# A change to a kernel

A Trainium2 kernel in raw Bass. Each change is traced through the code before it is run; then its result is given, and at the end why.

## The inputs

From the reference program:

~~~python
D_MODEL = 2048
BATCH = 1
SEQ = 256
DEPTH = 1
N_MEM = 256
MEM_HEADS = 4
MEM_HD = 256
BRANCH_WIDTH = 1024
MEM_WIDTH = MEM_HEADS * MEM_HD
HG_HEADS = 8
HG_DK = 128
HG_DV = 128
HG_WIDTH = HG_HEADS * HG_DK
HG_CHUNK = 64
MLA_HEADS = 8
MLA_Q_RANK = 512
MLA_KV_RANK = 512
MLA_NOPE = 128
MLA_ROPE = 64
MLA_V = 128
MLA_QK = MLA_NOPE + MLA_ROPE
MLA_WIDTH = MLA_HEADS * MLA_V
ROPE_THETA = 10000.0
Q_BLOCK = 128
N_BRANCH = 3
D_FF = -(-8 * D_MODEL // (3 * 256)) * 256
ALPHA = (2.0 * DEPTH) ** 0.25
BETA = (8.0 * DEPTH) ** -0.25
LN_EPS = 1e-5
RMS_EPS = 1e-6
IN_SPLITS = (HG_WIDTH, HG_WIDTH, HG_WIDTH, HG_WIDTH, HG_WIDTH,
             MLA_Q_RANK, MLA_KV_RANK, MLA_ROPE, MEM_WIDTH, N_BRANCH * D_MODEL)
IN_WIDTH = sum(IN_SPLITS)
kernel_name = "hybrid_hgrn2_mla_memory_deepnorm_encoder"
_drawn_inputs = setup_inputs
def setup_inputs(seed: int = 0) -> dict:
    key = jax.random.key(seed)
    ks = jax.random.split(key, 24)
    f32 = jnp.float32
    L = DEPTH
    def nrm(k, shape, scale):
        return jax.random.normal(k, shape, f32) * scale
    def gain(k, shape):
        return 1.0 + 0.02 * jax.random.normal(k, shape, f32)
    return {
        "x": nrm(ks[0], (BATCH, SEQ, D_MODEL), 1.0),
        "mem": nrm(ks[1], (BATCH, N_MEM, D_MODEL), 1.0),
        "positions": jnp.tile(jnp.arange(SEQ, dtype=jnp.int32)[None, :], (BATCH, 1)),
        "ln_emb_g": gain(ks[2], (D_MODEL,)),
        "ln_emb_b": nrm(ks[3], (D_MODEL,), 0.02),
        "hgrn_lb_logits": nrm(ks[4], (2, DEPTH + 1, HG_WIDTH), 0.5),
        "w_in": nrm(ks[5], (L, D_MODEL, IN_WIDTH), D_MODEL ** -0.5),
        "hgrn_norm_g": gain(ks[6], (L, HG_DV)),
        "mla_g_cq": gain(ks[7], (L, MLA_Q_RANK)),
        "mla_g_ckv": gain(ks[8], (L, MLA_KV_RANK)),
        "mla_w_uq": nrm(ks[9], (L, MLA_Q_RANK, MLA_HEADS * MLA_QK), MLA_Q_RANK ** -0.5),
        "mla_w_ukv": nrm(ks[10], (L, MLA_KV_RANK, MLA_HEADS * (MLA_NOPE + MLA_V)), MLA_KV_RANK ** -0.5),
        "mem_w_kv": nrm(ks[11], (L, D_MODEL, 2 * MEM_WIDTH), D_MODEL ** -0.5),
        "w_branch": nrm(ks[12], (L, N_BRANCH, BRANCH_WIDTH, D_MODEL), BETA * BRANCH_WIDTH ** -0.5),
        "w_o": nrm(ks[13], (L, D_MODEL, D_MODEL), BETA * D_MODEL ** -0.5),
        "ln1_g": gain(ks[14], (L, D_MODEL)),
        "ln1_b": nrm(ks[15], (L, D_MODEL), 0.02),
        "w_ffn_gate": nrm(ks[16], (L, D_MODEL, D_FF), D_MODEL ** -0.5),
        "w_ffn_up": nrm(ks[17], (L, D_MODEL, D_FF), D_MODEL ** -0.5),
        "w_ffn_down": nrm(ks[18], (L, D_FF, D_MODEL), BETA * D_FF ** -0.5),
        "ln2_g": gain(ks[19], (L, D_MODEL)),
        "ln2_b": nrm(ks[20], (L, D_MODEL), 0.02),
    }
def setup_inputs(seed=0):
    import zlib
    import numpy as np
    out = dict(_drawn_inputs(seed))
    spreads = {}
    factors = {'mem': 3.369,
     'ln_emb_b': 2.709,
     'hgrn_lb_logits': 8.0,
     'hgrn_norm_g': 177.424,
     'mla_g_cq': 8.0,
     'mla_g_ckv': 8.0,
     'mla_w_uq': 3.732,
     'mla_w_ukv': 3.011,
     'mem_w_kv': 3.171,
     'ln1_g': 2.673,
     'ln2_g': 24.731,
     'ln2_b': 24.382,
     'ln1_b': 6.073}
    for name, (base, spread) in spreads.items():
        noise = np.random.default_rng([zlib.crc32(name.encode()), seed]).standard_normal(out[name].shape)
        drawn = base * np.exp(spread * noise) if base else spread * noise
        out[name] = __import__('jax').numpy.asarray(drawn.astype(out[name].dtype))
    for name, factor in factors.items():
        out[name] = (out[name] * factor).astype(out[name].dtype)
    return out
~~~

## The kernel

This version passes the check below. Parts that the changes do not touch are left out, as marked.

~~~python
from contextlib import ExitStack
import numpy as np
import concourse.bass as bass
from concourse import mybir
F32 = mybir.dt.float32
F32R = mybir.dt.float32r
I32 = mybir.dt.int32
ALU = mybir.AluOpType
ACT = mybir.ActivationFunctionType
P = 128
D = 2048
T = 256
TT = T // P
KD = D // P
BW = 1024
NB = BW // P
RANK = 512
KR = RANK // P
HEADS = 8
NOPE, ROPE, VD = 128, 64, 128
# ... lines 21 to 25 left out
ALPHA = 2.0 ** 0.25
LN_EPS, RMS_EPS = 1e-5, 1e-6
MLA_SCALE = float(NOPE + ROPE) ** -0.5
MEM_SCALE = float(MEM_HD) ** -0.5
# ... lines 30 to 33 left out
ROUND = 12582912.0
PHASES = [("mem_k", 8), ("mem_v", 8), ("c_q", 4), ("c_kv", 4), ("f_fw", 8), ("f_bw", 8), ("q_hg", 8), ("i_hg", 8),
          ("uq_nope", 2), ("uq_rope", 1), ("uk", 2), ("uv", 2), ("k_rope", 1), ("q_mem", 8), ("g_hg", 8),
          ("gates", 48), ("branch", 24), ("w_o", 16), ("ffn", 88), ("down", 44)]
FIRST = {}
PIECES = 0
# ... lines 40 to 46 stand in the diff
_g = 0
# ... lines 48 to 54 stand in the diff
STATS_SLOT, NORM_SLOT = 6, 8
CONST_SLOT = 16
LN_SLOT = 11
HG_SLOT, HG_STEPS, PAIRS = FIRST["i_hg"] + 1, 13, 4
HG_END = HG_SLOT + HG_STEPS * PAIRS + 3
ATTN_SLOTS = [FIRST["q_mem"] + 4 + 4 * u for u in range(HEADS)] + [HG_END + 10 + 3 * u for u in range(MEM_HEADS)]
assert ATTN_SLOTS[-1] + 4 < FIRST["branch"]
# ... lines 62 to 67 left out
    def at(self, m):
        assert self.step % m == 0
        return self.c % m
# ... lines 71 to 75 left out
def hg_count(pair, step):
    return 11 * pair + (step if step < 10 else 10)
def encoder_program(nc, stream, mem_t, x, pos, ln_rows, lb_logits, hg_gain, c_gains, inv_freq, identity, level_masks,
# ... lines 79 to 83 left out
    def at(name, kb, shape, dt=F32):
        return nc.alloc_sbuf_tensor_at(name, [P] + shape, dt, offset=base + int(kb * KB))
# ... lines 86 to 88 left out
    act_hi = at("act_hi", 64, [KD, T], F32R)
    act_lo = at("act_lo", 80, [KD, T], F32R)
    ln2_rows = at("ln2_rows", 64, [2, D])
    ident = at("ident", 96, [P])
    masks = at("masks", 96.5, [7, P], I32)
    ones = at("ones", 100, [P])
# ... lines 95 to 97 left out
    small = at("small", 102.5, [256])
    f_fw = at("f_fw", 104, [HEADS, T])
    f_bw = at("f_bw", 112, [HEADS, T])
    q_hg = at("q_hg", 120, [HEADS, T])
    v_hg = at("v_hg", 128, [TT, BW])
# ... lines 103 to 113 left out
    yh_hi = at("yh_hi", 104, [NB, T], F32R)
    yh_lo = at("yh_lo", 112, [NB, T], F32R)
    g_hg = at("g_hg", 128, [HEADS, T])
    q_mem = at("q_mem", 120, [NB, T])
    k_mem = at("k_mem", 128, [NB, T])
    v_mem = at("v_mem", 136, [2, TT, 512])
# ... lines 120 to 126 stand in the diff
    c_lo = at("c_lo", 204, [2 * KR, T], F32R)
    ym_hi = at("ym_hi", 196, [NB, T], F32R)
    ym_lo = at("ym_lo", 204, [NB, T], F32R)
# ... lines 130 to 137 stand in the diff
    mem_raw = at("mem_raw", 164, [KD, T])
    mem_hi = at("mem_hi", 180, [KD, T], F32R)
    mem_lo = at("mem_lo", 196, [KD, T], F32R)
    h_tok = at("h_tok", 104, [TT, D])
    ln0_rows = at("ln0_rows", 120, [2, D])
    gate = at("gate", 176, [3, TT, 512])
    merged = at("merged", 120, [2, TT, 512])
    product = at("product", 128, [TT, 512])
    z = at("z", 196, [TT, D])
# ... lines 147 to 149 left out
    silu = at("silu", 212, [TT, 512])
    ff = at("ff", 216, [TT, 512])
    def cols(a, b):
        return small[:, a:b]
    lbl = small[:, 0:32].rearrange("p (d l h) -> p d l h", d=2, l=2)
    lb = small[:, 32:48].rearrange("p (d h) -> p d h", d=2)
    lb_rest = small[:, 48:64].rearrange("p (d h) -> p d h", d=2)
    lb_max = small[:, 64:80].rearrange("p (d h) -> p d h", d=2)
    hgain = cols(80, 81)
    invf = cols(81, 82)
    cgain = cols(84, 84 + 2 * KR)
    rope_sign = cols(92, 93)
    head_rows = cols(93, 95)
    mv = small[:, 96:100].rearrange("p (t k) -> p t k", t=2)
    rstd = cols(100, 102)
# ... lines 165 to 170 stand in the diff
        side = [ctx.enter_context(nc.psum_tensor(f"side{i}", [P, 512], F32)) for i in range(4)]
        def sem(name):
            return ctx.enter_context(nc.semaphore(name))
        raw_full = [sem(f"raw_full{i}") for i in range(4)]
        h_ready = sem("h_ready")
        l_ready = sem("l_ready")
        piece_used = sem("piece_used")
        pair_free = [sem(f"pair_free{i}") for i in range(2)]
# ... lines 179 to 184 left out
        const_in = sem("const_in")
        ident_in = sem("ident_in")
        ones_set = sem("ones_set")
# ... lines 188 to 193 left out
        turned = sem("turned")
        turned_h = sem("turned_h")
        turned_l = sem("turned_l")
        f_done = sem("f_done")
        lb_diff = sem("lb_diff")
        lb_exp = sem("lb_exp")
# ... lines 200 to 209 stand in the diff
        swapped = sem("swapped")
        rope_turned = sem("rope_turned")
        k_rotated = sem("k_rotated")
        kz_done = sem("kz_done")
        hg_made = sem("hg_made")
        hg_packed_q = sem("hg_packed_q")
# ... lines 216 to 252 left out
        def turn_bank(b, k0):
            if k0 and b >= 6:
                return side[b - 6][:]
            if k0 and b >= 4:
                return pair[(GROUP["w_o"] + 3) % 2][:, b - 4, :]
            return side[b % 4][:]
        def unit_at(n, later):
            return ATTN_SLOTS.index(n - later) if n - later in ATTN_SLOTS else None
        def wait_taken(eng, g):
            g = g if isinstance(g, Nth) else Nth(g)
            eng.wait_ge(pair_free[g.at(2)], g.over(2) + 1)
# ... lines 264 to 267 left out
        def _(sp):
            def phase(name, pattern, **sizes):
                return stream[FIRST[name]:FIRST[name] + dict(PHASES)[name]].rearrange(pattern, **sizes)
            def columns_of_two(n):
                half = 4 * 256
                for name in TWO_BY_256:
                    j = n.c - FIRST[name]
                    if 0 <= j < dict(PHASES)[name]:
# ... lines 276 to 281 stand in the diff
                        else:
                            c, m, q = j // 8, j // 4 % 2, j % 4
                            src = phase(name, "(c h m f) p e -> m f c p h e", h=2, m=2, f=2)[m, q // 2]
                            src = src[c] if n.i is None else src[bass.ds(n.i, 1)].rearrange("o p h e -> p (o h) e")
                        return src[:, :, q % 2 * half:(q % 2 + 1) * half]
            def load(n):
# ... lines 288 to 290 left out
                if part is None:
                    src, dst = stream[n.c] if n.i is None else stream[bass.ds(n.value(), 1)]\
                        .rearrange("o p c -> p (o c)"), raw[:, n.at(4), :]
                else:
                    src, dst = part, raw[:, n.at(4), :].rearrange("p (h c) -> p h c", h=2)
# ... lines 296 to 302 stand in the diff
                    a += 4 * rounds
                for n in range(a, b):
                    load(Nth(n))
            def gain_and_bias(dst, row, r, done):
                sp.dma_start(dst[:, r, :], ln_rows[row + r:row + r + 1, :].to_broadcast([P, D])).then_inc(done, 16)
            for c in range(8):
                two = slice(2 * c, 2 * c + 2)
# ... lines 310 to 315 left out
            for t in range(TT):
# ... lines 317 to 322 left out
            sp.dma_start(ident[:], identity).then_inc(ident_in, 16)
            loads(10, 12)
            sp.dma_start(masks[:], level_masks).then_inc(const_in, 16)
            sp.dma_start(small[:, 0:32], lb_logits).then_inc(const_in, 16)
            sp.dma_start(hgain, hg_gain).then_inc(const_in, 16)
            sp.dma_start(invf, inv_freq).then_inc(const_in, 16)
            sp.dma_start(cgain, c_gains).then_inc(const_in, 16)
            sp.dma_start(cols(92, 95), head_mask).then_inc(const_in, 16)
            sp.dma_start(cos[:].bitcast(I32), pos.to_broadcast([P, T])).then_inc(const_in, 16)
            loads(12, 20)
            sp.wait_ge(h_done, 8)
            for t in range(TT):
# ... lines 335 to 348 left out
            first = FIRST["branch"]
            loads(HG_END + 13, first)
            for k in range(12):
# ... lines 352 to 358 left out
                if k >= 3:
                    wait_taken(sp, GROUP["branch"] + k - 3)
# ... lines 361 to 363 left out
            first = FIRST["w_o"]
# ... lines 365 to 376 left out
            with sp.Fori(0, 11) as i:
                for j in range(8):
                    load(Nth(FIRST["ffn"] + j, i, 8))
# ... lines 380 to 385 left out
            for t in range(TT):
                for c in range(4):
                    part = slice(c * 512, (c + 1) * 512)
                    sp.wait_ge(out_rows, 4 * t + c + 1)
                    sp.dma_start(out[t * P:(t + 1) * P, part], z[:, t, part]).then_inc(out_done, 16)
            sp.wait_ge(out_done, 16 * 4 * TT)
        @block.gpsimd
        def _(pool):
            pool.memset(ones[:], 1.0).then_inc(ones_set, 1)
            def hg_pack_k(p, s):
# ... lines 396 to 401 left out
                if s == 11:
                    pool.wait_ge(hg_taken, hg_count(p, 9) + 1)
                    o = q_hg[:, 2 * p:2 * p + 2, :]
                    pool.tensor_tensor(dst, o, o, ALU.mult).then_inc(hg_packed_k, 1)
# ... lines 406 to 409 left out
                if s == 0:
                    pool.tensor_tensor(dst, pre_c[:], pre_d[:], ALU.add).then_inc(hg_packed_k, 1)
                    return
                w = 1 << (s - 1)
                for hand, src in ((0, pre_c), (1, pre_d)):
                    last = pool.tensor_copy(
# ... lines 416 to 428 stand in the diff
                    hg_pack_k(*now)
        @block.scalar
        def _(act):
            steps = [0]
            def chain(ins):
                steps[0] += 1
                ins.then_inc(act_step, 1)
                act.wait_ge(act_step, steps[0])
            def split_hi(n):
                act.wait_ge(raw_full[n.at(4)], (Nth(n.c // 4, n.i, n.step // 4).value() + 1) * 16)
                act.activation(weight_hi[:, n.at(4), :], raw[:, n.at(4), :], ACT.Copy).then_inc(h_ready, 1)
            def ended(n):
                act.wait_ge(piece_used, n.value() if isinstance(n, Nth) else n)
            def spill_group(n, g, unit, token_major=False):
                ended(n)
                for j in range(2 if token_major else 1):
# ... lines 445 to 447 left out
                    if token_major:
                        src = pair[g % 2][:, j, :]
                        dst = spill[:, w % 4, :]
                    else:
                        src = pair[g % 2][:, :, 0:T]
                        dst = spill[:, w % 4, :].rearrange("p (b t) -> p b t", b=2)
                    ins = act.activation(dst, src, ACT.Copy)
                    if j == (1 if token_major else 0):
                        ins.then_inc(pair_free[g % 2], 1)
                        wait_taken(act, g)
                    else:
                        chain(ins)
                    act.dma_start(scratch[w], spill[:, w % 4, :]).then_inc(spilled[w % 4], 16)
            def take(n, g, dst, func, columns=T):
                ended(n)
                act.activation(dst, pair[g % 2][:, :, 0:columns], func).then_inc(pair_free[g % 2], 1)
            for c in range(8):
                two = slice(2 * c, 2 * c + 2)
                act.wait_ge(mem_in[c], 16)
                act.activation(mem_hi[:, two, :], mem_raw[:, two, :], ACT.Copy).then_inc(mem_h, 1)
# ... lines 468 to 476 left out
            def root(k):
                act.wait_ge(var_ready, k + 1)
                r = rstd[:, k % 2:k % 2 + 1]
                act.activation(r, r, ACT.Sqrt).then_inc(root_ready, 1)
            def turned_part(b, k0):
                act.wait_ge(turned, k0 + b + 1)
                t, k = b // 4, 4 * (b % 4)
                act.activation(act_hi[:, k:k + 4, t * P:(t + 1) * P],
                               turn_bank(b, k0).rearrange("p (k t) -> p k t", k=4), ACT.Copy).then_inc(turned_h, 1)
            def load_table(func):
                act.activation(spare, hgain, func)
            def slot(n):
# ... lines 489 to 491 left out
                if n == CONST_SLOT:
                    act.wait_ge(lb_diff, 1)
                    act.activation(small[:, 0:32], small[:, 0:32], ACT.Exp).then_inc(lb_exp, 1)
# ... lines 495 to 501 left out
                for name, unit, count in (("mem_k", U_KM, 8), ("q_mem", U_QM, 8), ("g_hg", U_G, 8)):
                    j = n - FIRST[name]
                    if 2 <= j <= count and j % 2 == 0:
                        if name == "q_mem" and j == 2:
                            act.wait_ge(kz_done, 1)
                        spill_group(n, GROUP[name] + j // 2 - 1, unit + j // 2 - 1)
                j = n - FIRST["mem_v"]
                if j in (4, 8):
                    spill_group(n, GROUP["mem_v"] + j // 4 - 1, U_VM + 2 * (j // 4 - 1), True)
                j = n - FIRST["gates"]
                if 4 <= j <= 44 and j % 4 == 0:
                    spill_group(n, GROUP["gates"] + j // 4 - 1, U_GATES + 2 * (j // 4 - 1), True)
                for name, dst, func in (("f_fw", f_fw, ACT.Sigmoid), ("f_bw", f_bw, ACT.Sigmoid),
                                        ("q_hg", q_hg, ACT.Silu)):
                    j = n - FIRST[name]
                    if 2 <= j <= 8 and j % 2 == 0:
                        if name == "f_fw" and j == 2:
                            act.wait_ge(h_saved, 32)
                            act.wait_ge(turned, 8)
                        take(n, GROUP[name] + j // 2 - 1, dst[:, j - 2:j, :], func)
                j = n - FIRST["i_hg"]
# ... lines 523 to 539 stand in the diff
                        for b in range(2):
                            two = 2 * (j - 1) + b
                            take(n, GROUP[name] + two, dst[:, 2 * two:2 * two + 2, :], ACT.Copy)
                if n == FIRST["uq_rope"] + 1:
                    for w in range(4):
                        act.wait_ge(spilled[w], 16 * 2)
                    for b in range(2):
                        take(n, GROUP["uq_rope"] + b, rope_x[:, 2 * b:2 * b + 2, :], ACT.Copy)
# ... lines 548 to 550 left out
                if 1 <= j <= 2:
                    take(n, GROUP["uv"] + j - 1, v_mla[:, :, (j - 1) * 512:j * 512], ACT.Copy, 512)
                if n == FIRST["k_rope"] + 1:
                    act.wait_ge(q_rotated, 1)
                    ended(n)
                    g = GROUP["k_rope"]
                    act.activation(rope_x[:, 0, :], pair[g % 2][:, 0, 0:T], ACT.Copy).then_inc(pair_free[g % 2], 1)
# ... lines 558 to 560 left out
                if now and now[1] <= 8:
# ... lines 562 to 566 left out
                    if s == 0:
                        last = act.activation(q_hat[:, k % 2], q_hg[:, 2 * p:2 * p + 2, :], ACT.Copy)
                    else:
                        w = 1 << (s - 1)
                        for hand, src in ((0, pre_b), (1, pre_a)):
                            last = act.activation(
                                q_hat[:, k % 2].rearrange("p h (b e c) -> p (h b) e c", e=2, c=w)[:, :, hand, :],
                                src[:].rearrange("p h (b e c) -> p (h b) e c", e=2, c=w)[:, :, hand, :], ACT.Copy)
                    last.then_inc(hg_packed_q, 1)
                now = hg_at(n, 3)
                if now and now[1] == 11:
                    act.wait_ge(hg_taken, hg_count(*now) + 1)
                    act.activation(hg_rs[:], hg_rs[:], ACT.Sqrt).then_inc(hg_root, 1)
                if n == HG_END + 2:
                    act.wait_ge(g_back, 16)
                    act.activation(g_hg[:], g_hg[:], ACT.Sigmoid).then_inc(g_open, 1)
                if n == HG_END + 4:
                    act.wait_ge(hg_gated, 1)
                    act.activation(yh_hi[:], q_hg[:], ACT.Copy).then_inc(yh_h, 1)
                attention(n)
            def attention(n):
                u = unit_at(n, 1)
                if u is not None:
# ... lines 590 to 592 left out
                    scale = MLA_SCALE if u < HEADS else MEM_SCALE
                    for t in range(TT):
                        last = act.activation(prob[:, t, :], side[2][:, t * T:(t + 1) * T], ACT.Exp,
                                              bias=row_max[:, t:t + 1], scale=scale,
                                              accum_out=row_sum[:, t:t + 1])
                    last.then_inc(exped, 1)
# ... lines 599 to 606 left out
                if u is not None:
                    act.wait_ge(valued, u + 1)
                    if u < HEADS:
                        act.activation(ym_hi[:, u, :], side[3][:, 0:T], ACT.Copy).then_inc(y_h, 1)
# ... lines 611 to 650 left out
            def turned_ff(c):
                for t in range(TT):
                    act.wait_ge(ff_turned, c * 2 + (t + 1))
                    act.activation(ff_hi[:, bass.ds(c * 4, 4), t * P:(t + 1) * P],
                                   side[t][:].rearrange("p (k t) -> p k t", k=4), ACT.Copy).then_inc(ff_h, 1)
            def ffn_columns(i, first):
# ... lines 657 to 660 left out
                for j in range(8):
# ... lines 662 to 664 left out
                    if j == 3:
                        ended(nth(n + 4))
                        wait_taken(act, Nth(g - 1) if first else Nth(g - 1, i, 2))
                        act.activation(silu[:], pair[g % 2][:], ACT.Silu).then_inc(pair_free[g % 2], 1)
# ... lines 669 to 680 left out
        def _(dve):
            steps = [0]
            def chain(ins):
                steps[0] += 1
                ins.then_inc(dve_step, 1)
                dve.wait_ge(dve_step, steps[0])
            def split_lo(n):
                dve.wait_ge(h_ready, (n + 1).value())
                dve.tensor_tensor(weight_lo[:, n.at(4), :], raw[:, n.at(4), :], weight_hi[:, n.at(4), :].bitcast(F32),
                                  ALU.subtract).then_inc(l_ready, 1)
# ... lines 691 to 700 left out
            def row_stats(k, last):
# ... lines 702 to 704 left out
                dve.tensor_scalar(rstd[:, t:t + 1], mv[:, t, 1:2], LN_EPS, None, ALU.add).then_inc(var_ready, 1)
# ... lines 706 to 709 left out
            def norm_part(t, c, src, rows, done):
# ... lines 711 to 714 left out
                dve.scalar_tensor_tensor(out=v, in0=v, scalar=rstd[:, t:t + 1], in1=rows[:, 1, part], op0=ALU.mult,
                                         op1=ALU.add).then_inc(done, 1)
# ... lines 717 to 723 left out
            def lower_bounds(first):
                if first:
                    dve.wait_ge(const_in, 16 * 7)
                    chain(dve.tensor_tensor(lb_max, lbl[:, :, 0, :], lbl[:, :, 1, :], ALU.max))
                    for layer in range(2):
                        ins = dve.tensor_tensor(lbl[:, :, layer, :], lbl[:, :, layer, :], lb_max, ALU.subtract)
                    ins.then_inc(lb_diff, 1)
# ... lines 731 to 736 left out
            def angles():
# ... lines 738 to 747 left out
                dve.tensor_scalar(turns, turns, -1.0, float(np.pi / 2), ALU.mult, ALU.add).then_inc(angle, 1)
            def rotate(dst, blocks, k):
# ... lines 750 to 753 left out
                dve.tensor_tensor(other, other, s, ALU.mult).then_inc(rope_turned, 1)
                dve.wait_ge(rope_turned, k + 1)
                return dve.scalar_tensor_tensor(out=dst, in0=other, scalar=rope_sign, in1=x, op0=ALU.mult, op1=ALU.add)
            def hg_make(p, s):
# ... lines 758 to 764 left out
                if s == 0:
                    if p == 0:
                        for g in (2, 3):
                            wait_taken(dve, GROUP["q_hg"] + g)
# ... lines 769 to 772 left out
                    dve.tensor_tensor(pre_b[:], q_hg[:, hs, :], f_bw[:, hs, :], ALU.mult).then_inc(hg_made, 1)
# ... lines 774 to 779 left out
                def totals(tot, f):
                    if s == 2:
                        return f[:, hs, :].rearrange("p h (b e) -> p (h b) e", e=2)
                    at_ = 2 * T - 4 * T // w
# ... lines 784 to 787 left out
                for a, hand, tot, f in ((pre_a, 1, tot_fw, f_fw), (pre_b, 0, tot_bw, f_bw),
                                        (pre_c, 0, tot_fw, f_fw), (pre_d, 1, tot_bw, f_bw)):
                    by = totals(tot, f)[:, :, 1 - hand:2 - hand].to_broadcast([P, 2 * n, w])
                    last = dve.tensor_tensor(blocks(a, hand), blocks(a, hand), by, ALU.mult)
                if s < 8:
                    at_ = 2 * T - 4 * T // (2 * w)
                    for tot, f in ((tot_fw, f_fw), (tot_bw, f_bw)):
                        pairs = totals(tot, f)
                        flat = tot[:].rearrange("p h t -> p (h t)")
                        last = dve.tensor_tensor(flat[:, at_:at_ + 2 * n], pairs[:, :, 0], pairs[:, :, 1], ALU.mult)
                last.then_inc(hg_made, 1)
            def hg_take(p, s):
# ... lines 800 to 802 left out
                bank = side[k % 2]
# ... lines 804 to 809 left out
                elif s <= 7:
                    mask = masks[:, s - 1:s, :].to_broadcast([P, 4, P])
                    dve.copy_predicated(att[:].rearrange("p h m t -> p (h m) t"), mask,
                                        bank[:].rearrange("p (b t) -> p b t", b=4)).then_inc(hg_taken, 1)
# ... lines 814 to 818 left out
                else:
                    dve.tensor_scalar(hg_rs[:], bank[:].rearrange("p (h t) -> p h t", h=2), 1.0 / P, RMS_EPS, ALU.mult,
                                      ALU.add).then_inc(hg_taken, 1)
# ... lines 822 to 827 left out
            def attention(n):
                u = unit_at(n, 1)
                if u is not None:
# ... lines 831 to 834 left out
                    scale = MLA_SCALE if u < HEADS else MEM_SCALE
                    dve.tensor_scalar(row_max, row_max, -scale, None, ALU.mult).then_inc(maxed, 1)
                u = unit_at(n, 2)
                if u is not None:
                    dve.wait_ge(exped, u + 1)
                    chain(dve.reciprocal(row_sum, row_sum))
                    for t in range(TT):
                        last = dve.tensor_scalar(prob[:, t, :], prob[:, t, :], row_sum[:, t:t + 1], None, ALU.mult)
                    last.then_inc(p_done, 1)
            def attention_lo(n):
                u = unit_at(n, 4)
                if u is not None:
# ... lines 847 to 850 left out
                    else:
                        b = 2 * (u - HEADS)
                        dve.tensor_tensor(yc_lo[:, b:b + 2, :], side[3][:].rearrange("p (k t) -> p k t", k=2),
                                          yc_hi[:, b:b + 2, :].bitcast(F32), ALU.subtract).then_inc(y_l, 1)
            def slot(n):
# ... lines 856 to 866 left out
                if n in (STATS_SLOT, STATS_SLOT + 1):
                    t = n - STATS_SLOT
                    dve.wait_ge(x_in[t], 16)
                    for c in range(4):
                        last = part_stats(t, c, h_tok)
                    row_stats(t, last)
# ... lines 873 to 887 left out
                for d, (name, f) in enumerate((("f_fw", f_fw), ("f_bw", f_bw))):
                    j = n - FIRST[name]
                    if 2 <= j <= 8 and j % 2 == 0:
                        wait_taken(dve, GROUP[name] + j // 2 - 1)
                        for h in (j - 2, j - 1):
                            last = dve.tensor_scalar(f[:, h, :], f[:, h, :], lb_rest[:, d, h:h + 1], lb[:, d, h:h + 1],
# ... lines 894 to 915 stand in the diff
                    dve.wait_ge(trig, 2)
                    rotate(q_rope[:], 4, 0).then_inc(q_rotated, 1)
                if n == FIRST["k_rope"] + 2:
                    wait_taken(dve, GROUP["k_rope"])
                    rotate(rope_x[:, 1:2, :], 1, 1).then_inc(k_rotated, 1)
                    dve.wait_ge(k_rotated, 1)
                    for h in range(2):
                        last = dve.tensor_scalar(k_rope[:, h, :], rope_x[:, 1, :], head_rows[:, h:h + 1], None, ALU.mult)
                    last.then_inc(kz_done, 1)
                if n == HG_END + 3:
                    dve.wait_ge(g_open, 1)
                    dve.wait_ge(hg_normed, 4)
                    dve.tensor_tensor(q_hg[:], q_hg[:], g_hg[:], ALU.mult).then_inc(hg_gated, 1)
                if n == HG_END + 5:
                    dve.wait_ge(yh_h, 1)
                    dve.tensor_tensor(yh_lo[:], q_hg[:], yh_hi[:].bitcast(F32), ALU.subtract).then_inc(yh_l, 1)
                attention_lo(n)
            for n in range(1, FIRST["branch"]):
                slot(n)
            n = FIRST["branch"]
            split_lo(Nth(n + LOOK))
            g0 = GROUP["branch"]
            def lo_of_merged(c):
                for t in range(TT):
                    dve.wait_ge(merged_h, 2 * c + t + 1)
                    hi = act_hi[:, 4 * c:4 * c + 4, t * P:(t + 1) * P]
                    dve.tensor_tensor(act_lo[:, 4 * c:4 * c + 4, t * P:(t + 1) * P],
                                      side[(2 * c + t) % 4][:].rearrange("p (k t) -> p k t", k=4), hi.bitcast(F32),
                                      ALU.subtract).then_inc(merged_l, 1)
            for k in range(12):
# ... lines 946 to 955 left out
                dve.tensor_tensor(dst, pair[group % 2][:], gate[:, k % 3], ALU.mult).then_inc(pair_free[group % 2], 1)
                wait_taken(dve, group)
                if b:
                    dve.tensor_tensor(acc, acc, product[:], ALU.add).then_inc(merge_part if b == 1 else merged_sum, 1)
# ... lines 960 to 962 left out
            def residual(g, c):
                zc = z[:, :, c * 512:(c + 1) * 512]
                dve.scalar_tensor_tensor(out=zc, in0=zc, scalar=ALPHA, in1=pair[g % 2][:], op0=ALU.mult, op1=ALU.add)\
                   .then_inc(pair_free[g % 2], 1)
                wait_taken(dve, g)
                for t in range(TT):
                    last = part_stats(t, c, z)
                return last
            def last_residual(g, k):
                t = k % 2
                zc = z[:, t, 3 * 512:4 * 512]
                ins = dve.scalar_tensor_tensor(out=zc, in0=zc, scalar=ALPHA, in1=pair[g % 2][:, t, :], op0=ALU.mult,
# ... lines 975 to 977 left out
                else:
                    ins.then_inc(pair_free[g % 2], 1)
# ... lines 980 to 1011 left out
            def lo_of_ff(c):
                for t in range(TT):
                    dve.wait_ge(ff_h, c * 2 + (t + 1))
                    dst = bass.ds(c * 4, 4)
                    dve.tensor_tensor(ff_lo[:, dst, t * P:(t + 1) * P],
                                      side[t][:].rearrange("p (k t) -> p k t", k=4),
                                      ff_hi[:, dst, t * P:(t + 1) * P].bitcast(F32), ALU.subtract).then_inc(ff_l, 1)
            def ffn_columns(i, first):
# ... lines 1020 to 1027 left out
                wait_taken(dve, Nth(g) if first else Nth(g, i, 2))
                dve.tensor_tensor(ff[:], pair[(g + 1) % 2][:], silu[:], ALU.mult).then_inc(pair_free[(g + 1) % 2], 1)
# ... lines 1030 to 1053 left out
        def _(pe):
# ... lines 1055 to 1060 left out
            def features(n, out, width, column, kts, k0, hi, lo, first, last, parts=None):
                w_hi = weight_hi[:, n.at(4), :].rearrange("p (k c) -> p k c", c=width)
                w_lo = weight_lo[:, n.at(4), :].rearrange("p (k c) -> p k c", c=width)
                for k in range(kts):
# ... lines 1065 to 1070 left out
                    mm = pe.matmul(out, w_lo[:, k, f], hi[:, a, :], start=False, stop=last and k == kts - 1)
                return mm
            def tokens(n, g, k0, hi, lo, first, last, tiles=(0, 1)):
# ... lines 1074 to 1078 left out
                for t in tiles:
                    out = pair[g % 2][:, t, :].rearrange("p (h c) -> p h c", h=2)
                    for k in range(4):
# ... lines 1082 to 1084 left out
                        mm = pe.matmul(out, lo[:, k0 + k, tok], w_hi[:, k, :], start=False, stop=last and k == 3)
                return mm
            def f_piece(n, g, half, hi, lo, halves=2, parts=None, between=None):
# ... lines 1088 to 1090 left out
                for b in range(2):
                    mm = features(n, pair[g.at(2)][:, b, 0:T], 256, b * P, 8, 8 * half, hi, lo, half == 0,
# ... lines 1093 to 1095 left out
                mm.then_inc(piece_used, 1)
            def t_piece(n, g, quarter, quarters, hi, lo, between=None):
# ... lines 1098 to 1100 left out
                first, last = quarter == 0, quarter == quarters - 1
                if between:
                    tokens(n, g, 4 * quarter, hi, lo, first, last, (0,))
                    between()
                    mm = tokens(n, g, 4 * quarter, hi, lo, first, last, (1,))
                else:
                    mm = tokens(n, g, 4 * quarter, hi, lo, first, last)
                mm.then_inc(piece_used, 1)
            def tile_by_tile(n, g, count, quarters, hi, lo, between=None):
                for t in range(TT):
                    for q in range(quarters - count, quarters):
                        m = n - quarters + q
                        mm = tokens(Nth(m), g, 4 * q, hi, lo, q == 0, q == quarters - 1, (t,))
                        if t == 1:
                            mm.then_inc(piece_used, 1)
                            if between:
                                between(q)
                    if t == 0:
                        mm.then_inc(tile_summed, 1)
            def four_blocks(n, g, hi, lo, k0):
                begin(n)
                for b in range(4):
                    if b % 2 == 0:
                        begin_group(g + b // 2)
                    mm = features(n, pair[(g + b // 2) % 2][:, b % 2, 0:T], 512, b * P, 4, k0, hi, lo, True, True)
                mm.then_inc(piece_used, 1)
            def turn(b, src, k0, rows):
# ... lines 1128 to 1135 left out
                for j in range(4):
                    mm = pe.transpose(turn_bank(b, k0)[:, j * P:(j + 1) * P], src[:, t, (k + j) * P:(k + j + 1) * P],
                                      ident[:])
                mm.then_inc(turned, 1)
            def hg_multiply(p, s):
# ... lines 1141 to 1143 left out
                bank = side[k % 2]
                if k >= 2:
                    pe.wait_ge(hg_taken, k - 1)
                if s <= 8:
                    pe.wait_ge(hg_packed_q, 9 * p + s + 1)
                    pe.wait_ge(hg_packed_k, 10 * p + s + 1)
                    for h in range(2):
                        for m in range(TT):
                            keys = m if s < 8 else 1 - m
                            mm = pe.matmul(bank[:, (2 * h + m) * P:(2 * h + m + 1) * P],
                                           k_hat[:, k % 2, h, keys * P:(keys + 1) * P],
                                           q_hat[:, k % 2, h, m * P:(m + 1) * P], start=True, stop=True)
                elif s == 9:
                    pe.wait_ge(hg_taken, k)
                    for h in range(2):
                        for m in range(TT):
                            o = bank[:, (2 * h + m) * P:(2 * h + m + 1) * P]
                            v = slice((2 * p + h) * VD, (2 * p + h + 1) * VD)
                            pe.matmul(o, v_hg[:, m, v], att[:, h, m, :], start=True, stop=False)
                            mm = pe.matmul(o, v_hg[:, 1 - m, v], att_x[:, h, m, :], start=False, stop=True)
                else:
                    pe.wait_ge(hg_packed_k, 10 * (p + 1))
                    mm = pe.matmul(bank[:], ones[:], k_hat[:, k % 2].rearrange("p h t -> p (h t)"), start=True,
                                   stop=True)
                mm.then_inc(hg_mult, 1)
            def attention(n):
                u = unit_at(n, 2)
                if u is not None:
# ... lines 1172 to 1174 left out
                    for k in range(2):
                        for t in range(TT):
                            at_ = k * T + t * P
                            mm = pe.transpose(side[3][:, at_:at_ + P], prob[:, t, k * P:(k + 1) * P], ident[:])
                    mm.then_inc(p_turned, 1)
                u = unit_at(n, 3)
                if u is not None:
                    pe.wait_ge(pt_done, u + 1)
                    if u < HEADS:
                        for k in range(2):
                            mm = pe.matmul(side[3][:, 0:T], v_mla[:, k, u * VD:(u + 1) * VD], prob_t[:, k, :],
                                           start=k == 0, stop=k == 1)
                    else:
                        for b in range(2):
                            f = (2 * (u - HEADS) + b) * P
                            for k in range(2):
                                mm = pe.matmul(side[3][:, b * T:(b + 1) * T],
                                               v_mem[:, f // 512, k, f % 512:f % 512 + P], prob_t[:, k, :],
                                               start=k == 0, stop=k == 1)
                    mm.then_inc(valued, 1)
                u = unit_at(n, 0)
# ... lines 1196 to 1202 stand in the diff
                        pe.wait_ge(mem_back, 48)
                    for t in range(TT):
                        out, tok = side[2][:, t * T:(t + 1) * T], slice(t * P, (t + 1) * P)
                        if u < HEADS:
                            pe.matmul(out, q_nope[:, u, tok], k_nope[:, u, :], start=True, stop=False)
                            mm = pe.matmul(out, q_rope[:, u // 2, tok], k_rope[:, u % 2, :], start=False, stop=True)
                        else:
                            for j in range(2):
                                b = 2 * (u - HEADS) + j
                                mm = pe.matmul(out, q_mem[:, b, tok], k_mem[:, b, :], start=j == 0, stop=j == 1)
                    mm.then_inc(scored, 1)
            def after(n):
                if LN_SLOT <= n < LN_SLOT + 4:
# ... lines 1216 to 1229 stand in the diff
                attention(n)
            def f_phase(name, count, hi, lo):
                for j in range(count):
                    n = FIRST[name] + j
                    parts = mem_l if name == "mem_k" and j < 2 else None
                    f_piece(Nth(n), Nth(GROUP[name] + j // 2), j % 2, hi, lo, parts=parts)
                    after(n)
            def t_phase(name, count, quarters, hi, lo):
                for j in range(count):
                    n = FIRST[name] + j
                    t_piece(Nth(n), GROUP[name] + j // quarters, j % quarters, quarters, hi, lo)
                    after(n)
# ... lines 1242 to 1249 stand in the diff
            f_piece(Nth(FIRST["f_fw"] + 2), Nth(GROUP["f_fw"] + 1), 0, act_hi, act_lo)
            f_piece(Nth(FIRST["f_fw"] + 3), Nth(GROUP["f_fw"] + 1), 1, act_hi, act_lo)
            with pe.Fori(0, 5) as i:
                for j in range(4):
                    f_piece(Nth(FIRST["f_fw"] + 4 + j, i, 4), Nth(GROUP["f_fw"] + 2 + j // 2, i, 2), j % 2, act_hi,
                            act_lo)
            t_phase("i_hg", 8, 4, act_hi, act_lo)
            for name, c in (("uq_nope", 0), ("uq_rope", 0), ("uk", 1)):
                pe.wait_ge(c_lo_done, c + 1)
                for j in range(GROUPS[name] // 2):
                    n = FIRST[name] + j
                    four_blocks(Nth(n), GROUP[name] + 2 * j, c_hi, c_lo, KR * c)
                    after(n)
            for j in range(2):
                n = FIRST["uv"] + j
                begin_group(GROUP["uv"] + j)
                tokens(Nth(n), GROUP["uv"] + j, KR, c_hi, c_lo, True, True).then_inc(piece_used, 1)
                after(n)
# ... lines 1268 to 1270 left out
            features(n, pair[GROUP["k_rope"] % 2][:, 0, 0:T], P, 0, KD, 0, act_hi, act_lo, True, True)\
                .then_inc(piece_used, 1)
            after(n.c)
            f_phase("q_mem", 8, act_hi, act_lo)
            f_phase("g_hg", 8, act_hi, act_lo)
            t_phase("gates", 48, 4, act_hi, act_lo)
            pe.wait_ge(yh_l, 1)
            pe.wait_ge(y_l, UNITS_ATTN)
            def turn_tokens(src, bank):
                for j in range(4):
                    mm = pe.transpose(bank[:, j * P:(j + 1) * P], src[:, j * P:(j + 1) * P], ident[:])
                return mm
            def turn_merged(c):
                pe.wait_ge(merged_sum, c + 1)
                for t in range(TT):
                    if c >= 2:
                        pe.wait_ge(merged_l, 2 * c + t - 3)
                    turn_tokens(merged[:, c % 2, t, :], side[(2 * c + t) % 4]).then_inc(m_turned, 1)
# ... lines 1289 to 1311 left out
            def turn_ff(c):
                pe.wait_ge(pair_free[(GROUP["ffn"] + 1) % 2], Nth(GROUP["ffn"] + 1).over(2) + 1 + c)
                for t in range(TT):
                    turn_tokens(ff[:, t, :], side[t]).then_inc(ff_turned, 1)
# ... lines 1316 to 1338 left out
    at, begin = 0, {}
# ... lines 1340 to 1424 left out
~~~

## The check

Each version is built for the chip and then run in the instruction-level simulator with its race detector on. The run must end, and the outputs must be finite and agree with the reference within bounds. A version can fail by a data race, a semaphore race, a deadlock, NaN or inf, wrong values, a read of memory that it has not written, or a refusal by the build. The simulator fills memory that was never written with NaN and refuses most reads of bytes that still belong to an earlier tile.

## Change 1, to the kernel above

~~~diff
--- before.py
+++ after.py
@@ -40,7 +40,7 @@
 for _name, _count in PHASES:
     FIRST[_name] = PIECES
     PIECES += _count
-GROUPS = {"mem_k": 4, "mem_v": 2, "q_mem": 4, "g_hg": 4, "f_fw": 4, "f_bw": 4, "q_hg": 4, "i_hg": 2, "c_q": 2, "c_kv": 2,
+GROUPS = {"mem_k": 4, "mem_v": 2, "q_mem": 4, "g_hg": 4, "f_fw": 4, "f_bw": 4, "q_hg": 4, "i_hg": 2, "c_q": 1, "c_kv": 1,
           "uq_nope": 4, "uq_rope": 2, "uk": 4, "uv": 2, "k_rope": 1, "gates": 12, "branch": 12, "w_o": 4, "ffn": 22,
           "down": 4}
 GROUP = {}
@@ -48,7 +48,7 @@
 for _name, _count in PHASES:
     GROUP[_name] = _g
     _g += GROUPS[_name]
-TWO_BY_256 = ("gates", "branch", "ffn")
+TWO_BY_256 = ("c_q", "c_kv", "gates", "branch", "ffn")
 U_KM, U_VM, U_QM, U_G, U_GATES = 0, 4, 8, 12, 16
 LOOK = 2
 UNITS = U_GATES + 24
@@ -120,7 +120,7 @@
     q_nope = at("q_nope", 160, [HEADS, T])
     q_rope = at("q_rope", 168, [4, T])
     k_nope = at("k_nope", 172, [HEADS, T])
-    c_raw = at("c_raw", 180, [2 * KR, T])
+    c_tok = at("c_tok", 180, [2, TT, RANK])
     k_rope = at("k_rope", 180, [2, T])
     v_mla = at("v_mla", 188, [TT, BW])
     c_hi = at("c_hi", 196, [2 * KR, T], F32R)
@@ -130,8 +130,7 @@
     yc_hi = at("yc_hi", 160, [NB, T], F32R)
     yc_lo = at("yc_lo", 168, [NB, T], F32R)
     spill = at("spill", 212, [4, 512])
-    c_sq = at("c_sq", 136, [KR, T])
-    c_rs = at("c_rs", 140, [T])
+    c_sq = at("c_sq", 136, [RANK])
     rope_x = at("rope_x", 212, [4, T])
     rope_swapped = at("rope_swapped", 216, [4, T])
     prob = at("prob", 220, [2, T])
@@ -165,6 +164,7 @@
     row_max = cols(104, 106)
     row_sum = cols(106, 108)
     spare = cols(108, 109)
+    c_ss = small[:, 110:114].rearrange("p (j t) -> p j t", j=2)
     stats = small[:, 128:176].rearrange("p (t c k) -> p t c k", t=2, c=4)
     with ExitStack() as ctx:
         pair = [ctx.enter_context(nc.psum_tensor(f"pair{i}", [P, 2, 512], F32)) for i in range(2)]
@@ -200,10 +200,11 @@
         angle = sem("angle")
         trig = sem("trig")
         c_squared = sem("c_squared")
-        c_summed = sem("c_summed")
         c_var = sem("c_var")
         c_root = sem("c_root")
+        c_inverse = sem("c_inverse")
         c_scaled = sem("c_scaled")
+        c_turned = sem("c_turned")
         c_hi_done = sem("c_hi_done")
         c_lo_done = sem("c_lo_done")
         q_rotated = sem("q_rotated")
@@ -276,6 +277,9 @@
                         if name == "gates":
                             c, b, q = j // 12, j // 4 % 3, j % 4
                             src = phase(name, "(c h b f) p e -> c b f p h e", h=2, b=3, f=2)[c, b, q // 2]
+                        elif name in ("c_q", "c_kv"):
+                            q = j
+                            src = phase(name, "(h f) p e -> f p h e", h=2)[q // 2]
                         elif name == "branch":
                             c, b, q = j // 6, j // 2 % 3, j % 2
                             src = phase(name, "(c h b) p e -> c b p h e", h=2, b=3)[c, b]
@@ -296,7 +300,7 @@
                 sp.dma_start(dst, src).then_inc(raw_full[n.at(4)], 16)
             def loads(a, b):
                 rounds = (b - a) // 4
-                if rounds > 1 and b <= FIRST["gates"]:
+                if rounds > 1 and (b <= FIRST["c_q"] or FIRST["f_fw"] <= a and b <= FIRST["gates"]):
                     with sp.Fori(0, rounds) as i:
                         for j in range(4):
                             load(Nth(a + j, i, 4))
@@ -416,13 +420,6 @@
                         dst.rearrange("p h (b e c) -> p (h b) e c", e=2, c=w)[:, :, hand, :],
                         src[:].rearrange("p h (b e c) -> p (h b) e c", e=2, c=w)[:, :, hand, :])
                 last.then_inc(hg_packed_k, 1)
-            for j in range(2):
-                for g in range(2):
-                    wait_taken(pool, GROUP["c_q"] + 2 * j + g)
-                if j:
-                    pool.wait_ge(c_summed, j)
-                c = c_raw[:, KR * j:KR * (j + 1), :]
-                pool.tensor_tensor(c_sq[:], c, c, ALU.mult).then_inc(c_squared, 1)
             for n in range(HG_SLOT, HG_END + 1):
                 now = hg_at(n, 0)
                 if now:
@@ -523,17 +520,28 @@
                 if j in (4, 8):
                     c = j // 4 - 1
                     take(n, GROUP["i_hg"] + c, v_hg[:, :, c * 512:(c + 1) * 512], ACT.Copy, 512)
-                j = n - FIRST["c_q"]
-                if 2 <= j <= 8 and j % 2 == 0:
-                    take(n, GROUP["c_q"] + j // 2 - 1, c_raw[:, j - 2:j, :], ACT.Copy)
                 for j in range(2):
-                    if n == FIRST["c_q"] + 5 + 4 * j:
+                    first, bank = FIRST["c_q"] + 4 * j, pair[(GROUP["c_q"] + j) % 2]
+                    if n == first + 4:
+                        ended(n)
+                        for t in range(TT):
+                            ins = act.activation(c_sq[:], bank[:, t, :], ACT.Square, accum_out=c_ss[:, j, t:t + 1])
+                            if t == 0:
+                                chain(ins)
+                        ins.then_inc(c_squared, 1)
                         act.wait_ge(c_var, j + 1)
-                        act.activation(c_rs[:], c_rs[:], ACT.Sqrt).then_inc(c_root, 1)
-                    if n == FIRST["c_q"] + 6 + 4 * j:
-                        act.wait_ge(c_scaled, j + 1)
-                        act.activation(c_hi[:, KR * j:KR * (j + 1), :], c_raw[:, KR * j:KR * (j + 1), :], ACT.Copy)\
-                           .then_inc(c_hi_done, 1)
+                        act.activation(c_ss[:, j, :], c_ss[:, j, :], ACT.Sqrt).then_inc(c_root, 1)
+                    if n == first + 5:
+                        act.wait_ge(c_inverse, j + 1)
+                        for t in range(TT):
+                            act.activation(c_tok[:, j, t, :], bank[:, t, :], ACT.Copy, scale=c_ss[:, j, t:t + 1])\
+                               .then_inc(c_scaled if t == 0 else pair_free[(GROUP["c_q"] + j) % 2], 1)
+                    if n == first + 6:
+                        act.wait_ge(c_turned, j + 1)
+                        act.wait_ge(const_in, 16 * 7)
+                        for k in range(KR):
+                            act.activation(c_hi[:, KR * j + k, :], side[2 + k // 2][:, k % 2 * T:(k % 2 + 1) * T],
+                                           ACT.Copy, scale=cgain[:, KR * j + k:KR * j + k + 1]).then_inc(c_hi_done, 1)
                 for name, dst in (("uq_nope", q_nope), ("uk", k_nope)):
                     j = n - FIRST[name]
                     if 1 <= j <= 2:
@@ -894,22 +902,22 @@
                                                      ALU.mult, ALU.add)
                         last.then_inc(f_done, 1)
                 for j in range(2):
-                    if n == FIRST["c_q"] + 5 + 4 * j:
-                        dve.wait_ge(c_summed, j + 1)
-                        dve.tensor_scalar(c_rs[:], side[2][:, 0:T], 1.0 / RANK, RMS_EPS, ALU.mult, ALU.add)\
+                    first = FIRST["c_q"] + 4 * j
+                    if n == first + 4:
+                        dve.wait_ge(c_squared, j + 1)
+                        dve.tensor_scalar(c_ss[:, j, :], c_ss[:, j, :], 1.0 / RANK, RMS_EPS, ALU.mult, ALU.add)\
                            .then_inc(c_var, 1)
-                    if n == FIRST["c_q"] + 6 + 4 * j:
                         dve.wait_ge(c_root, j + 1)
-                        chain(dve.reciprocal(c_rs[:], c_rs[:]))
-                        for b in range(KR * j, KR * (j + 1)):
-                            last = dve.scalar_tensor_tensor(out=c_raw[:, b, :], in0=c_raw[:, b, :],
-                                                            scalar=cgain[:, b:b + 1], in1=c_rs[:],
-                                                            op0=ALU.mult, op1=ALU.mult)
-                        last.then_inc(c_scaled, 1)
-                        s = slice(KR * j, KR * (j + 1))
-                        dve.wait_ge(c_hi_done, j + 1)
-                        dve.tensor_tensor(c_lo[:, s, :], c_raw[:, s, :], c_hi[:, s, :].bitcast(F32), ALU.subtract)\
-                           .then_inc(c_lo_done, 1)
+                        dve.reciprocal(c_ss[:, j, :], c_ss[:, j, :]).then_inc(c_inverse, 1)
+                    if n == first + 6:
+                        for k in range(KR):
+                            b = KR * j + k
+                            dve.wait_ge(c_hi_done, KR * j + 2 * (k // 2) + 2)
+                            last = dve.scalar_tensor_tensor(out=c_lo[:, b, :],
+                                                            in0=side[2 + k // 2][:, k % 2 * T:(k % 2 + 1) * T],
+                                                            scalar=cgain[:, b:b + 1], in1=c_hi[:, b, :].bitcast(F32),
+                                                            op0=ALU.mult, op1=ALU.subtract)
+                        last.then_inc(c_lo_done, 1)
                 if n == FIRST["uq_rope"] + 2:
                     for b in range(2):
                         wait_taken(dve, GROUP["uq_rope"] + b)
@@ -1196,7 +1204,7 @@
                 if u is not None:
                     if u == 0:
                         pe.wait_ge(kz_done, 1)
-                        pe.wait_ge(c_var, 2)
+                        pe.wait_ge(c_lo_done, 2)
                     else:
                         pe.wait_ge(exped, u)
                     if u == HEADS:
@@ -1216,14 +1224,17 @@
                     for b in (2 * (n - LN_SLOT), 2 * (n - LN_SLOT) + 1):
                         turn(b, h_tok, 0, h_done)
                 for j in range(2):
-                    if n == FIRST["c_q"] + 4 + 4 * j:
-                        pe.wait_ge(ones_set, 1)
-                        pe.wait_ge(c_squared, j + 1)
+                    if n == FIRST["c_q"] + 5 + 4 * j:
+                        pe.wait_ge(c_scaled, j + 1)
+                        wait_taken(pe, GROUP["c_q"] + j)
                         if j:
-                            pe.wait_ge(c_var, j)
-                        for b in range(KR):
-                            mm = pe.matmul(side[2][:, 0:T], ones[:], c_sq[:, b, :], start=b == 0, stop=b == KR - 1)
-                        mm.then_inc(c_summed, 1)
+                            pe.wait_ge(c_lo_done, j)
+                        for k in range(KR):
+                            for t in range(TT):
+                                at_ = k % 2 * T + t * P
+                                mm = pe.transpose(side[2 + k // 2][:, at_:at_ + P], c_tok[:, j, t, k * P:(k + 1) * P],
+                                                  ident[:])
+                        mm.then_inc(c_turned, 1)
                 now = hg_at(n, 1)
                 if now:
                     hg_multiply(*now)
@@ -1242,8 +1253,9 @@
             f_phase("mem_k", 8, mem_hi, mem_lo)
             t_phase("mem_v", 8, 4, mem_hi, mem_lo)
             pe.wait_ge(turned_l, 8)
-            f_phase("c_q", 4, act_hi, act_lo)
-            f_phase("c_kv", 4, act_hi, act_lo)
+            t_phase("c_q", 4, 4, act_hi, act_lo)
+            t_phase("c_kv", 4, 4, act_hi, act_lo)
+            pe.wait_ge(ones_set, 1)
             f_piece(Nth(FIRST["f_fw"]), Nth(GROUP["f_fw"]), 0, act_hi, act_lo)
             after(FIRST["f_fw"])
             f_piece(Nth(FIRST["f_fw"] + 1), Nth(GROUP["f_fw"]), 1, act_hi, act_lo)
~~~

### Trace

1. Hunks in order.
- `GROUPS`: c_q and c_kv go from 2 groups to 1 each. `TWO_BY_256` gains both names.
- `c_raw` becomes `c_tok` [2, TT, 512] at 180 KB. `c_sq` shrinks to [512] at 136, and `c_rs` goes.
- `c_ss` is added at small columns 110 to 113.
- Semaphores: `c_summed` is removed; `c_inverse` and `c_turned` are added.
- `columns_of_two` gets a c_q/c_kv source, and `loads` rolls its loop under a narrower condition.
- Pool: the squaring loop is removed.
- ACT: Square with accumulator, Sqrt, scaled copy to `c_tok`, then four copies from side[2] and side[3] to `c_hi`.
- DVE: variance, reciprocal, then `c_lo` from the side banks.
- PE attention: `c_var` becomes `c_lo_done`.
- PE `after`: the ones-matmul at slots +4, +8 becomes transposes at slots +5, +9.
- PE phases: `t_phase` for both names, plus a wait on `ones_set`.

2. Numbering. `PHASES` gives mem_k 0, mem_v 8, c_q 16, c_kv 20, f_fw 24, f_bw 32. Groups are mem_k 0-3, mem_v 4-5, c_q 6, c_kv 7, f_fw 8-11. Before, f_fw began at 10, so all later groups drop by two and keep their parity. c_q accumulates in pair[0], c_kv in pair[1], and f_fw begins in pair[0] again.

3. Loads. For c_q, `"(h f) p e -> f p h e"` with h=2 over 4 pieces gives f=2. Trips q=0..3 index f=0,0,1,1 and take column halves 0,1,0,1, all in range. `loads(12, 20)` has two rounds; b=20 exceeds 16 and a=12 is below 24, so it is unrolled. The new branch has no `n.i` form, and any range starting below 24 and ending beyond 16 is unrolled. That is consistent for the printed call. The calls between 20 and the later phases are left out.

4. Space. `c_tok` is 2*2*512*4 = 8192 bytes, 180 to 188 KB. It overlaps `mem_hi` (180 to 196), whose last reader is piece 15. The first `c_tok` write is at ACT slot 21, after `ended(20)`, so that reader has completed. `c_hi` at 196 overlaps `mem_lo`, covered by the same wait. `c_ss` ends at column 114 and `stats` begins at 128. `c_sq` lies inside its old range.

5. Statistics for j=0. At ACT slot 20, `ended(n)` needs `piece_used` >= 20, so pieces 16-19 have finished pair[0]. Square t=0 is chained before Square t=1 rewrites `c_sq`; t=1 raises `c_squared` to 1. DVE at slot 20 waits for 1, writes `c_ss` and raises `c_var`. ACT takes Sqrt and raises `c_root`; DVE takes the reciprocal and raises `c_inverse`. Each same-bytes handover has a semaphore. Could ACT and DVE wait on each other inside slot 20? The order is ACT, DVE, ACT, DVE, and each wait's producer comes earlier on the other queue, so no cycle. The reads of `c_ss` by both Square rows are distinct columns.

6. Scaled copies. At ACT slot 21, t=0 increments `c_scaled` and t=1 increments pair_free[0]. PE at `after(21)` waits for `c_scaled` >= 1 and `wait_taken(pe, 6)`, that is pair_free[0] >= 4: groups 0, 2, 4, 6. Each half of `c_tok` is covered by its own wait.

7. Side banks for j=0. The PE transposes write side[2] and side[3]; earlier users were the layer-norm turns, and `pe.wait_ge(turned_l, 8)` precedes c_q. The fp32 transposes use `ident`, as those turns do. ACT at slot 22 waits for `c_turned` >= 1 and increments `c_hi_done` four times. Can DVE read a bank while ACT reads it? The Trainium skill's PSUM page says two engines' reads of one bank collide too. DVE waits for 2 before k=0,1 (side[2]) and for 4 before k=2,3 (side[3]); by then ACT has left that bank. It closes on `KR * j + 2 * (k // 2) + 2`. `cgain` is behind `const_in` >= 112, and DVE inherits that order through `c_hi_done`. One PSUM input per DVE instruction: in1 is `c_hi` in SBUF.

8. Values for j=0: mean square 1/RANK plus eps, root, inverse, per-token scale, then per-feature gain after the turn. `c_lo` = side*gain - c_hi. The algebra matches the old form.

9. Now j=1. ACT slot 24 needs `piece_used` >= 24, and slot 25 writes `c_tok[:, 1]` and raises `c_scaled` to 2. The PE part has the condition `n == FIRST["c_q"] + 5 + 4 * j`, i.e. n = 16+5+4 = 25. Who calls `after(25)`? `t_phase("c_q")` calls after(16..19) and `t_phase("c_kv")` after(20..23). Then come piece 24, `after(FIRST["f_fw"])` = after(24), and `f_piece(Nth(FIRST["f_fw"] + 1), ...)` for piece 25.

10. What follows piece 25? The old hunk covers lines 1242 to 1249 and ends with that f_piece. The listing goes on directly at 1250 with `f_piece(Nth(FIRST["f_fw"] + 2), ...)`, then +3, then the `pe.Fori(0, 5)` over pieces 28 to 47 with no `after` in it. The next call of `after` is in `t_phase("i_hg", 8, ...)`, with n = 48. So `after(25)` is never called. The old condition +4+4j gave 20 and 24, both called; the shift to +5 loses the second.

11. Consequence. The j=1 transposes are never emitted and `c_turned` stops at 1. ACT at slot 26 (`first + 6` with first=20) executes `act.wait_ge(c_turned, 2)`, with no other producer in any printed line. ACT then performs no further weight splits, so `h_ready` stops. DVE slot 26 waits for `c_hi_done` >= 6 while only 4 increments exist. PE runs out of split pieces a few beyond 26, and the weight loads stall behind it. Even apart from that, PE would wait on `c_lo_done` >= 2 before the uk pieces.

12. Remaining places. Does anything in the f_fw path rescue it? The take of group 8 at slot 26 stands before the c block in ACT's slot and does not touch `c_turned`. `pe.wait_ge(ones_set, 1)` is met by the Pool memset. The Pool loop removed took its `c_summed` waits along; no `c_summed` or `c_rs` use remains in the printed code.

13. Weighing. The j=0 path shows no race or bad operand before slot 26. The missing `after(25)` is independent of schedule and leaves a wait on 2 with one increment. The forecast is a hang, with ACT stuck on `c_turned`.

Verdict before the run: it deadlocks (chance of passing: 3 in 100).

### Result

The version deadlocked.

~~~text
DeadlockException: Deadlock detected!
simulate(): machine quiescent with 55 timeline(s) still parked — deadlock:
  core 0 I-1024: parked on SemWait { wait: SyncWait { sync_type: semaphore, id: 148, ant_name: Some("c_turned"), wait_mode: sem_ge_imm, wait_value: Some(2), wait_reg: None }, receive_overhead_ns: 4 }
  core 0 I-203: parked on SemWait { wait: SyncWait { sync_type: semaphore, id: 106, ant_name: Some("piece_used"), wait_mode: sem_ge_imm, wait_value: Some(30), wait_reg: None }, receive_overhead_ns: 0 }
  core 0 I-2230: parked on SemWait { wait: SyncWait { sync_type: semaphore, id: 149, ant_name: Some("c_hi_done"), wait_mode: sem_ge_imm, wait_value: Some(6), wait_reg: None }, receive_overhead_ns: 7 }
[cut]
~~~

## Trying a fix

Steps 10 and 11 found this fault. `c_turned` is parked at 2 because `after(25)` is never called; `c_hi_done` at 6 follows from it. The cut message names no engine for `piece_used` at 30. The repair must supply that call after piece 25.

~~~diff
--- before.py
+++ after.py
@@ -1260,4 +1260,5 @@
             after(FIRST["f_fw"])
             f_piece(Nth(FIRST["f_fw"] + 1), Nth(GROUP["f_fw"]), 1, act_hi, act_lo)
+            after(FIRST["f_fw"] + 1)
             f_piece(Nth(FIRST["f_fw"] + 2), Nth(GROUP["f_fw"] + 1), 0, act_hi, act_lo)
             f_piece(Nth(FIRST["f_fw"] + 3), Nth(GROUP["f_fw"] + 1), 1, act_hi, act_lo)
~~~

At n = 25 PE waits for `c_scaled` 2, `pair_free[1]` 4 and `c_lo_done` 1. ACT slot 25 and DVE slot 22 supply them without needing piece 26, so no cycle forms. `c_turned` reaches 2 and `c_hi_done` 8. No other condition in the printed `after` holds at 25. The remaining risk is a later race over reused space, or wrong values, that the hang hid; the printed offsets show none. Chance of passing: 87 in 100.

The patched version passed the check.

The run confirms that the second block's transposes are now emitted and that no race, deadlock or wrong value remains in the simulator; the patched version was not run on a chip. The patch cures the fault: it supplies the missing work and leaves every wait of the change in place. It gives up no part of the change, and the printed lines show no other place to mend. That `hg_at` yields nothing for slot 25 rests on left-out lines.

## Why change 1 failed

The rule is that a wait needs enough increments in the program, and it follows from the code alone: a condition inside `after` emits instructions only for those values of `n` with which `after` is called. Before the change the condition stood one slot earlier, within the slots that had a call. A chip would hang too, since no instruction supplies the second increment (not run).

The trace in hindsight. The forecast before the first run was right. Steps 9 to 11 decided it, and recounted they hold. One clause of step 5 is wrong: the two Square rows do not read `c_ss`, they write it through `accum_out=c_ss[:, j, t:t + 1]`. The columns are distinct all the same, so its closing stands. The message confirms both parked waits named in step 11. The patched version leaves the load order, bank reads and buffer overlaps of steps 3 to 8 unchanged, so its pass supports their closings in the simulator. Step 3 left the unseen `loads` calls open, and that pass settles them for this check.

To carry over. When work is moved to another slot of a hand-placed per-slot hook, list every slot for which the engine's code really calls the hook, unrolled pieces and runtime loops included. Then compare the increments emitted with the waits in the other engines' slots.
